# A change to a kernel

A Trainium2 kernel in raw Bass. Each change is traced through the code before it is run; then its result is given, and at the end why.

## The inputs

From the reference program:

~~~python
D_MODEL = 1024
BATCH = 1
SEQ = 256
DEPTH = 1
MEM_LEN = 256
SSM_WIDTH = 512
SSM_GROUP = 16
SSM_GROUPS = SSM_WIDTH // SSM_GROUP
SSM_STATE = 64
DSA_HEADS = 8
DSA_HEAD_DIM = 64
IDX_HEADS = 4
IDX_DIM = 64
IDX_TOPK_MAX = 256
Q_BLOCK = 128
MEM_HEADS = 4
MEM_HEAD_DIM = 128
N_BRANCHES = 3
ROPE_THETA = 10000.0
N_GROUPS = 4
EXPERTS_PER_GROUP = 8
N_EXPERTS = N_GROUPS * EXPERTS_PER_GROUP
TOP_K_EXPERTS = 2
EXPERT_FF = 512
EPS = 1e-6
IN_SPLITS = (SSM_WIDTH, DSA_HEADS * DSA_HEAD_DIM, DSA_HEAD_DIM, DSA_HEAD_DIM, IDX_HEADS * IDX_DIM, IDX_DIM, IDX_HEADS, MEM_HEADS * MEM_HEAD_DIM, N_BRANCHES * D_MODEL)
IN_COLS = sum(IN_SPLITS)
F32 = jnp.float32
DEPTH_2 = 2
SWA_HEADS = 8
SWA_KV_HEADS = 2
SWA_HEAD_DIM = 64
SWA_WINDOW = 128
SWA_BLOCK = 128
GLA_HEADS = 4
GLA_DK = D_MODEL // 2 // GLA_HEADS
GLA_DV = D_MODEL // GLA_HEADS
GLA_GATE_RANK = 16
GLA_TAU = 16.0
GLA_CHUNK = 64
D_FF = 2816
SWA_Q_W = SWA_HEADS * SWA_HEAD_DIM
SWA_KV_W = SWA_KV_HEADS * SWA_HEAD_DIM
def setup_inputs(seed=0):
    out = dict(first_inputs(seed))
    for name, value in second_inputs(seed + 1).items():
        if name != "x":
            out[name + "_2"] = value
    return out
def setup_inputs(seed=0):
    import zlib
    import numpy as np
    out = dict(_drawn_inputs(seed))
    spreads = {}
    factors = {'g_mem': 2.828,
     'lam_re': 8.0,
     'g_q': 3.005,
     'g_k': 4.494,
     'g_qm': 4.674,
     'g_km': 3.171,
     'b_group': 3.103,
     'b_expert': 3.42,
     'ffn1_norm_2': 4.233,
     'mix_norm_2': 3.057,
     'swa_q_norm_2': 8.0,
     'swa_k_norm_2': 8.0,
     'swa_sinks_2': 4.661,
     'gla_gate_bias_2': 2.988,
     'gla_out_norm_2': 6.419,
     'ffn2_norm_2': 5.13}
    for name, (base, spread) in spreads.items():
        noise = np.random.default_rng([zlib.crc32(name.encode()), seed]).standard_normal(out[name].shape)
        drawn = base * np.exp(spread * noise) if base else spread * noise
        out[name] = __import__('jax').numpy.asarray(drawn.astype(out[name].dtype))
    for name, factor in factors.items():
        out[name] = (out[name] * factor).astype(out[name].dtype)
    return out
~~~

## The kernel

This version passes the check below. Parts that the changes do not touch are left out, as marked.

~~~python
from contextlib import ExitStack
import numpy as np
import concourse.bass as bass
from concourse import mybir
F32 = mybir.dt.float32
F32R = mybir.dt.float32r
BF16 = mybir.dt.bfloat16
I32 = mybir.dt.int32
ALU = mybir.AluOpType
ACT = mybir.ActivationFunctionType
AX = mybir.AxisListType.X
P = 128
D = 1024
KB = D // P
SEQ = 256
NT = SEQ // P
# ... lines 17 to 22 left out
SSM_TILES = 16
# ... lines 24 to 26 left out
SLOTS = 32
# ... lines 28 to 34 left out
GROUP_TILES = 4
PIECES = 2
# ... lines 37 to 51 left out
SCAN_PANELS = ("km", "vm", "kvi", "q", "qm")
SCAN_PIECES = [(n, kh, t) for n in SCAN_PANELS for kh in range(2) for t in range(2)]
PIECES_WAITING = {1: 2}
PRE_SPLIT = [("up", br, c) for br in ("ssm", "dsa", "mem") for c in range(2)] + [(("wo", c), kh) for c in range(2) for kh in range(2)]
# ... lines 56 to 59 left out
SIGNALS = ("meansq rstd rows gained turned_hi turned ssm_act ssm_vec ssm_params ssm_weights trig angle rope_angle "
           "rope_trig u_rows scanned rotated mixed gate_rows gelu_in gelu evacuated heads heads_turned values "
           "relued maxed exped probs probs_turned branch gates residual route_in route silu hidden "
           "hidden_turned masks places spots tables normed picked gathered gated "
# ... lines 64 to 99 left out
def gather_of(q):
    return q // GROUP_TILES + 1, q % GROUP_TILES // (GROUP_TILES // PIECES)
def has_gather(q):
    return q % (GROUP_TILES // PIECES) == 0 and gather_of(q)[0] < TILE_GROUPS
# ... lines 104 to 110 left out
def plan():
    units, shape, tiles = Order(), {}, Order()
    marks = {s: Order() for s in SIGNALS}
    banks, fills, bank_of = [Order() for _ in range(8)], [], {}
# ... lines 115 to 119 left out
        bank_of[name] = b
# ... lines 121 to 199 left out
    mark("values", "dsa")
    mark("relued", (0, 0), (0, 1), (1, 0), (1, 1))
    mark("branch", "ssm", ("dsa", 0), "ssm_rest", ("dsa", 1), ("mem", 0), ("mem", 1))
    for tag, pairs in (("dsa", 4), ("mem", 2)):
# ... lines 204 to 212 left out
    small_scores("dsa", 0, 4)
    small_probs("dsa", 0, 4)
    small_scores("dsa", 1, 4)
    small(("dsa", "O", 0))
# ... lines 217 to 219 left out
    small_probs("dsa", 1, 4)
    small_scores("mem", 0, 2)
    small_scores("mem", 1, 2)
    small(("dsa", "O", 1))
# ... lines 224 to 229 left out
    mark("gates", "ssm", "dsa", "mem")
    for i, br in enumerate(("ssm", "dsa", "mem")):
# ... lines 232 to 295 left out
    def tile_period(q):
        if has_gather(q):
            g, i = gather_of(q)
            fill(("G", g, i), 2 + i)
            mark("gathered", (g, i))
        if q + 1 < TILES:
            for half in range(2):
                tiles.event(("gu", q + 1, half))
# ... lines 304 to 316 left out
    for i in range(PIECES):
        fill(("G", 0, i), 2 + i)
        mark("gathered", (0, i))
    for half in range(2):
        tiles.event(("gu", 0, half))
# ... lines 322 to 382 left out
    for t in range(2):
        small(("A", t))
# ... lines 385 to 414 left out
def bass_hybrid_moe_then_swa_gla(nc, A, out):
    units, unit_shape, banks, bank_of, marks, tiles = plan()
    unit_names = list(units.at)
    PRE_UNITS = unit_names.index((("wo", 1), 1)) + 1
    with ExitStack() as ctx:
        def sbuf(name, shape, dt=F32):
            return ctx.enter_context(nc.sbuf_tensor(name, shape, dt))
        def semaphore(name):
            return ctx.enter_context(nc.semaphore(name))
# ... lines 424 to 446 left out
        xn = sbuf("xn", [P, NT, D])
# ... lines 448 to 452 left out
        posi = sbuf("posi", [P, 2], I32)
        ps = ctx.enter_context(nc.psum_tensor("ps", [P, 8, 512], F32))
# ... lines 455 to 501 left out
        head_rows = area(o, SEQ + 384 + 32)
# ... lines 503 to 509 left out
        cc = area(o, 2, SSM_TILES, 32); o += 1024
# ... lines 511 to 518 left out
        pos_row_i = area(o_kvi, SEQ).bitcast(I32)
        bn = area(o_q, 2, SSM_TILES, 32)
# ... lines 521 to 524 left out
        sc_a = xn[:, 0, 0:512].rearrange("p (a b) -> p a b", b=SEQ)
# ... lines 526 to 531 left out
        key_bias = xn[:, 1, 0:2 * SEQ].rearrange("p (t s) -> p t s", s=SEQ)
# ... lines 533 to 536 left out
        o_pT = o; probsT = area(o, 2, 8, P); o += 2048
# ... lines 538 to 542 left out
        scr1 = xn[:, 0, :]
# ... lines 544 to 553 left out
        packed_rows = [area(KB * P * i, KB, GROUP_TILES, SLOTS) for i in range(2)]
# ... lines 555 to 581 left out
        before = area(o, P); o += P
# ... lines 583 to 636 left out
        probs2 = xn[:, :, :].rearrange("p a (h s) -> p (a h) s", s=SEQ)
        etmp = xn[:, 0, :].rearrange("p (a b) -> p a b", b=SEQ)
        kuT = xn[:, 1, :].rearrange("p (a b) -> p a b", b=SEQ)
        h_full2 = area(o, KB, SEQ)
        sil2 = area(o + 2048, 2, 512)
        hid2 = area(o + 3072, 2, 512)
        end_rows = view_at("end_rows", [P, 2, 2, SEQ], at_W + 4 * o_gab, F32R)
        probs_of = [probs2, area(o_gab, 8, SEQ)]
        done = {s: semaphore(s) for s in SIGNALS}
        bank_filled = [semaphore(f"bank_filled{b}") for b in range(8)]
        bank_freed = [semaphore(f"bank_freed{b}") for b in range(8)]
        weights_loaded = [semaphore(f"weights_loaded{i}") for i in range(RAW)]
        hi_split = semaphore("hi_split")
        lo_split = semaphore("lo_split")
        unit_used = semaphore("unit_used")
        cast_loaded = [semaphore(f"cast_loaded{i}") for i in range(CAST_SLOTS)]
# ... lines 653 to 658 stand in the diff
        pre_hi = semaphore("pre_hi")
        pre_lo = semaphore("pre_lo")
        pre_loaded = [semaphore(f"pre_loaded{i}") for i in range(PRE_RAW)]
        expert_loaded = [semaphore(f"expert_loaded{i}") for i in range(RING)]
        expert_used = semaphore("expert_used")
        tables_loaded = semaphore("tables_loaded")
        first_loaded = [semaphore(f"first_loaded{i}") for i in range(2)]
        x_loaded = semaphore("x_loaded")
        mem_loaded = semaphore("mem_loaded")
        const_loaded = semaphore("const_loaded")
        rows_loaded = semaphore("rows_loaded")
        par_loaded = semaphore("par_loaded")
        b_loaded = semaphore("b_loaded")
        c_loaded = semaphore("c_loaded")
        pos_loaded = semaphore("pos_loaded")
        zeroed = semaphore("zeroed")
        block2_loaded = semaphore("block2_loaded")
        wgl_loaded = semaphore("wgl_loaded")
        stored = semaphore("stored")
        vector_step = semaphore("vector_step")
        scalar_step = semaphore("scalar_step")
        pool_step = semaphore("pool_step")
# ... lines 681 to 684 left out
            def nth(self, signal, event):
                return marks[signal].number(event, self.regs) + 1
            def fills(self, name):
                return banks[bank_of[name]].number(name, self.regs) + 1
            def psum(self, name):
                return ps[:, bank_of[name], :]
# ... lines 691 to 726 left out
        x_dram = A["x"].rearrange("a (t p) d -> p (a t) d", p=P)
        out_dram = out.rearrange("a (t p) d -> p (a t) d", p=P)
        def unit_source(name, regs):
# ... lines 730 to 733 left out
            if n0 in ("km", "vm"):
                return rows(A["w_mem_kv"][0], n1, 512 * (n0 == "vm"))
            if n0 in IN1 and len(name) == 2:
                return rows(A["w_in"][0], n1, IN1[n0][0])
            if n0 == "glu":
                return rows(A["w_glu"][0], 0, 0)
            if n0 == "up":
                return rows(A["w_up_" + n1][0], 0, 512 * name[2])
            if n0 in ("g", "u", "d"):
# ... lines 743 to 745 left out
                m = A["ffn" + tag[2] + {"g": "_w_gate_2", "u": "_w_up_2", "d": "_w_down_2"}[n0]][l]
# ... lines 747 to 756 left out
            if isinstance(n0, tuple):
                kind, c = n0
                if kind == "gate":
                    return rows(A["w_in"][0], n1, IN1["gate"][0] + 512 * c)
                if kind == "wo":
                    return rows(A["w_out"][0], n1, 512 * c)
                if kind == "wo2":
                    return rows(A["w_out_2"][regs["layer"]], n1, 512 * c)
                if kind == "pb":
                    return rows(A["w_proj_b_2"][regs["layer"]], n1, 512 * c)
                return rows(A["w_in_2"][regs["layer"]], n1, IN2[kind][0] + 512 * c)
            if n0 == "pa":
                return rows(A["w_proj_a_2"][regs["layer"]], 0, 512 * n1)
            return rows(A["w_in_2"][regs["layer"]], n1, IN2[n0][0])
# ... lines 771 to 784 left out
        def _(sp):
            E = Engine()
            sp.dma_start(x_sb[:, :, :], x_dram).then_inc(x_loaded, 16)
            def load(name):
                if E.regs:
                    sp.wait_ge(lo_split, E.unit_value(name) - (RAW - 1))
                sp.dma_start(E.raw_view(name), unit_source(name, E.regs)).then_inc(weights_loaded[E.raw_slot(name)], 16)
# ... lines 792 to 799 left out
            def pre_load(name):
                n0 = units.at[name][0]
                if n0 >= PRE_RAW:
                    sp.wait_ge(unit_used, n0 + 1 - PRE_RAW)
                sp.dma_start(E.pre_view(name), unit_source(name, {})).then_inc(pre_loaded[E.pre_slot(name)], 16)
# ... lines 805 to 807 left out
            def load_pair(n, halves, cond=None):
                if n < RING:
                    sp.wait_ge(unit_used, ring_freed_by[n])
                    if n == 2:
                        sp.wait_ge(done["rows"], marks["rows"].number(("m", 1, 1), {}) + 1)
                else:
                    sp.wait_ge(expert_used, n + 1 - RING)
                for at, src in zip(ring_at[n % RING], halves):
                    sp.dma_start(ring[n % RING][:, at:at + UNIT], src, cond=cond).then_inc(expert_loaded[n % RING], 16)
            def load_gate_up(q, e, cond=None, halves=range(2)):
                for half in halves:
                    src = [A[m][0][e, half * 512:half * 512 + 512, :].rearrange("(p k) n -> p (k n)", k=4)
                           for m in ("w_gate", "w_up")]
                    load_pair(E.pair_number(("gu", q, half)), src, cond)
            def load_down(q, e, cond=None):
# ... lines 823 to 831 stand in the diff
                sp.sem_inc(weights_loaded[i], 16 * len(range(i, PRE_UNITS + 2, RAW)))
            load_gate_up(0, 0, halves=(1,))
            load_gate_up(1, 1)
            load_down(0, 0)
            load_gate_up(2, FIXED_AT.index(2))
            late_expert, late_used = [None] * EXTRA_TILES, [None] * EXTRA_TILES
            def late_known(j):
                if j == 0:
                    sp.wait_ge(done["tables"], E.nth("tables", 0))
                late_expert[j] = sp.value_load(ex_i[0:1, j:j + 1], min_val=0, max_val=EXPERTS - 1)
                late_used[j] = sp.value_load(ex_i[0:1, 16 + j:17 + j], min_val=0, max_val=1)
            def expert_of(q):
# ... lines 844 to 852 left out
            sp.wait_ge(expert_used, E.pair_number(("gu", LAST, 1)) + 1)
            for l in range(LAYERS):
                E.regs["layer"] = l
                for i, name in enumerate(stretch_l1):
                    if l > 0:
                        load(name)
                    else:
                        sp.dma_start(first_raw[i], unit_source(name, E.regs)).then_inc(first_loaded[i], 16)
                if l == 0:
                    sp.wait_ge(expert_used, E.pair_number(("d", LAST - 1)) + 1)
# ... lines 863 to 867 left out
            sp.wait_ge(done["residual"], marks["residual"].n)
            sp.dma_start(out_dram, x_sb[:, :, :]).then_inc(stored, 16)
            sp.wait_ge(stored, 16)
        @block.tensor
        def _(pe):
# ... lines 873 to 961 left out
            def scan_piece(n, kh, t):
                lhs, name = m_full if n in ("km", "vm") else a_full, (n, kh)
# ... lines 964 to 968 left out
                if n == "km":
# ... lines 970 to 1038 left out
            def turn_rows(tag, src=xn):
# ... lines 1040 to 1067 left out
            pe.wait_ge(mem_loaded, 16)
            for hh in range(2):
                for t in range(2):
                    turn_part("mem", hh, t, xn)
# ... lines 1072 to 1080 left out
            def read_out(pair):
                tiles_ = (2 * pair, 2 * pair + 1)
                pe.wait_ge(done["rotated"], nth("rotated", tiles_[1]))
                terms = ((cc[:, 1], 0, 0), (cc_minus, 0, 1), (cc[:, 0], 1, 0), (cc[:, 1], 1, 1))
# ... lines 1085 to 1138 left out
            def up(br, c):
                pe.wait_ge(done["branch"], nth("branch", "ssm_rest" if br == "ssm" else (br, 1)))
                i = ("ssm", "dsa", "mem").index(br)
                rows_panel([("up", br, c)], [("up", br, c, t) for t in range(2)], (branch_hi[i], y_hi[:, i]))
            def dsa_scores(t):
                scores("dsa", t, 4, lambda h, t_: qT[64 * (h % 2):64 * (h % 2) + 64, h // 2, t_ * P:t_ * P + P],
                       lambda h: kT[64 * (h % 2):64 * (h % 2) + 64, 0, :])
            def dsa_attended(t):
                pe.wait_ge(done["values"], nth("values", "dsa"))
                attended("dsa", t, 4, lambda h, s_: vpad[:, s_, h % 2, :], probsT)
# ... lines 1149 to 1152 left out
            def mem_attended(t):
                attended("mem", t, 2, lambda h, s_: vm_sb[:, s_, h * P:h * P + P], probsT[:, :, 4 * t:4 * t + 4])
# ... lines 1155 to 1178 left out
            turn_probs("dsa", 0, 4, probs)
# ... lines 1180 to 1187 left out
            turn_probs("dsa", 1, 4, probs)
# ... lines 1189 to 1197 left out
            up("dsa", 0)
            mem_attended(1)
            up("dsa", 1)
# ... lines 1201 to 1294 left out
                return spare
            def gather(g, i):
                dst = bank(("G", g, i))
                for j in range(4):
                    kb = 4 * i + j
                    for t in range(2):
                        m = pe.matmul(dst[:, j * P:j * P + P], xn[:, t, kb * P:kb * P + P], pick[:, t, :],
                                      start=t == j == 0, stop=t == 1 and j == 3, skip_group_check=True)
                fill(m, ("G", g, i))
            def first_gather(i, t):
                dst = bank(("G", 0, i)) if t == 0 else ps[:, bank_of[("G", 0, i)], :]
                for j in range(4):
# ... lines 1307 to 1312 stand in the diff
                pe.wait_ge(expert_loaded[n % RING], n // RING * 32 + 32)
                return n % RING
# ... lines 1315 to 1325 stand in the diff
                            m = pe.matmul(dst[SLOTS * c:SLOTS * c + SLOTS, 0:SEQ].rearrange("p (a n) -> p a n", n=P), a, w,
                                          start=half == j == 0, stop=half == 1 and j == 3,
                                          skip_group_check=True, tile_position=(0, SLOTS * c))
                            if q not in (0, 2) and half == j == c == 0:
                                m.then_inc(expert_used, 1)
                    if half == 0:
                        m.then_inc(expert_used, 1)
                if 1 in halves:
                    fill(m, ("gu", q))
            def expert_down(q):
                dst = bank(("ey", q))
                slot = landed(E.pair_number(("d", q)))
# ... lines 1338 to 1360 left out
            def period(q, acc):
# ... lines 1362 to 1370 left out
                if q < LAST:
                    if (q + 1) % GROUP_TILES == 0:
                        pe.wait_ge(done["gathered"], nth("gathered", ((q + 1) // GROUP_TILES, PIECES - 1)))
                    expert_gate_up(q + 1)
# ... lines 1375 to 1382 left out
                    m = scatter(PAIRS - 1, acc, c)
                    if c == 1:
                        m.then_inc(done["scattered"], 1)
                    for t in range(2):
                        close(("moe", "acc", c, t), acc[t][c])
                keep_warm(spare, 1)
                turn_half("n1", 0, "residual", "moe")
                keep_warm(spare, 2)
            def experts():
                rows = route()
                pe.wait_ge(done["normed"], nth("normed", 1))
                pe.wait_ge(first_half_picked, 1)
# ... lines 1395 to 1402 stand in the diff
                for j in range(2):
                    for t in range(2):
                        m = pe.matmul(dst[:, 0:2 * TILES], slot_hot[:, t, j], tile_hot[:, t, j].rearrange("p a q -> p (a q)"),
                                      start=j == 0 and t == 0, stop=j == 1 and t == 1)
                fill(m, "slot_weights")
                expert_gate_up(0, (1,))
                expert_gate_up(1)
                pe.wait_ge(done["expert_turned"], nth("expert_turned", 0))
                expert_down(0)
                for j in range(2):
                    for t in range(2):
                        m = pe.matmul(rows[:, j * SEQ + t * P:j * SEQ + t * P + P],
# ... lines 1415 to 1463 left out
            for l in range(LAYERS):
# ... lines 1465 to 1540 left out
                for t in range(2):
                    dst = bank(("A", t))
# ... lines 1543 to 1545 left out
                    fill(m, ("A", t))
# ... lines 1547 to 1584 left out
                for c in range(2):
                    rows_panel([("pa", c)], [("pa", c, t) for t in range(2)], (y_hi[:, 0], y_lo[:, 0]))
                    turn_half("o", c, "rows", "o", xn)
                for c in range(2):
                    rows_panel(halves(("pb", c)), [("pb", c, t) for t in range(2)], fresh="o",
                               between=(lambda: turn_half("m2", 0, "rows", "m2", rb)) if c == 1 else None)
                for c in range(2):
                    rows_panel(halves(("wo2", c)), [("wo2", c, t) for t in range(2)], fresh="m2",
                               meanwhile=(lambda: turn_half("m2", 1, "rows", "m2", rb)) if c == 0 else None,
                               between=(lambda: turn_half("n3", 0, "residual", "wo2")) if c == 1 else None)
                glu("ff2", hid2, TAIL_FF, "n3", lambda: turn_half("n3", 1, "residual", "wo2"),
                    next_layer if l + 1 < LAYERS else None)
                del regs["layer"]
        @block.scalar
        def _(act):
            E = Engine(counts_steps=True)
# ... lines 1601 to 1613 stand in the diff
                    act.wait_ge(unit_used, E.unit_value(name) + (ahead - (SPLIT - 1)))
                act.wait_ge(weights_loaded[E.raw_slot(name, ahead)], (E.unit_value(name) + ahead) // RAW * 16 + 16)
                act.activation(E.hi_view(name, ahead), E.raw_view(name, ahead), ACT.Copy).then_inc(hi_split, 1)
            def hi1(name):
                n0 = PRE_SPLIT.index(name)
                earlier = PRE_SPLIT[n0 - RAW] if n0 >= RAW else CAST_UNITS[(7, 10, 11)[n0]]
                act.wait_ge(unit_used, E.unit_value(earlier) + 1)
                act.wait_ge(pre_loaded[E.pre_slot(name)], E.pre_loads(name))
                act.activation(E.pre_halves(name)[0], E.pre_view(name), ACT.Copy).then_inc(pre_hi, 1)
            def minus(name):
                n0 = units.at[name][0]
                hi_, lo_ = E.cast_halves(name)
# ... lines 1626 to 1628 left out
                act.activation(lo_, hi_.bitcast(F32), ACT.Copy, scale=-1.0).then_inc(negated, 1)
            def copy_out(name, signal_event, dst, src=None, func=ACT.Copy, scale=1.0, signal="evacuated"):
# ... lines 1631 to 1636 left out
                if signal_event is not None:
                    act.sem_inc(done[signal], 1)
# ... lines 1639 to 1653 left out
            def turned_hi(tag, full=None, to=a_hi, parts=range(2)):
                for hh in parts:
                    for t in range(2):
# ... lines 1657 to 1664 left out
                        act.activation(to[at], src, ACT.Copy).then_inc(done["turned_hi"], 1)
# ... lines 1666 to 1690 left out
            act.wait_ge(c_loaded, 16)
            act.activation(cc[:, 1], cc[:, 1], ACT.Copy, scale=-1.0).then_inc(scalar_step, 1)
            act.wait_ge(scalar_step, step.next())
            tables(0)
            act.wait_ge(mem_loaded, 16)
            stats("mem", xn, junk_mem)
            act.wait_ge(done["ssm_params"], nth("ssm_params", "b"))
            act.activation(cc_minus, cc[:, 0], ACT.Copy, scale=-1.0).then_inc(scalar_step, 1)
# ... lines 1699 to 1701 left out
            for i, (n, dst, w) in enumerate((("km", km_sb, 512), ("vm", vm_sb, 512), ("kvi", kvi, 452), ("q", q_sb, 512),
# ... lines 1703 to 1705 left out
                for t in range(2):
                    copy_out((n, t), (n, t), dst[:, t, 0:w], lambda p_: p_[:, 0:w],
                             scale=r_of["mem" if n in ("km", "vm") else "x"][:, t:t + 1])
                if i in (1, 2):
                    tables(1 + i)
                if i == 1:
                    act.wait_ge(unit_used, E.unit_value(("vm", 1)) + 1)
                    act.wait_ge(done["turned"], nth("turned", ("x", 1, 1)))
                    act.activation(g_hi, a_full[:, :, :], ACT.Copy).then_inc(done["gate_rows"], 1)
                    act.wait_ge(done["gate_rows"], nth("gate_rows", "hi"))
                    act.activation(g_lo[:, :, :], g_hi.bitcast(F32), ACT.Copy, scale=-1.0).then_inc(gate_rows_negated, 1)
# ... lines 1717 to 1751 left out
            for t in range(2):
                for p in range(2):
# ... lines 1754 to 1757 left out
                    act.sem_inc(done["relued"], 1)
            minus((("gate", 2), 1))
            for h in range(2):
# ... lines 1761 to 1764 left out
                act.sem_inc(done["evacuated"], 1)
# ... lines 1766 to 1779 left out
                    if h == n - 1:
                        ins.then_inc(done["exped"], 1)
                        act.wait_ge(done["exped"], nth("exped", (tag, t)))
                    else:
                        ins.then_inc(scalar_step, 1)
                        act.wait_ge(scalar_step, step.next())
            def probs_out(tag, t, pairs, pT):
                for p in range(pairs):
                    act.wait_ge(bank_filled[bank_of[(tag, "PT", t, p)]], fills((tag, "PT", t, p)))
                    p_ = psum((tag, "PT", t, p)).rearrange("p (h s q) -> p s h q", h=2, s=2)
                    act.activation(pT[:, :, 2 * p:2 * p + 2, :], p_, ACT.Copy).then_inc(bank_freed[bank_of[(tag, "PT", t, p)]], 1)
                    act.wait_ge(bank_freed[bank_of[(tag, "PT", t, p)]], fills((tag, "PT", t, p)))
                    act.sem_inc(done["probs_turned"], 1)
# ... lines 1793 to 1800 stand in the diff
            def attended_hi(tag, t, slot):
                name = (tag, "O", t)
                act.wait_ge(bank_filled[bank_of[name]], fills(name))
                act.activation(branch_hi[slot][:, :, t * P:t * P + P], psum(name).rearrange("p (i s) -> p i s", s=P), ACT.Copy)\
                    .then_inc(branch_rounded, 1)
            attended_hi("dsa", 0, 1)
            act.wait_ge(done["branch"], nth("branch", "ssm"))
            act.wait_ge(unit_used, E.unit_value((("gate", 4), 1)) + 1)
            act.activation(branch_hi[0], y_full[:, 0], ACT.Copy).then_inc(branch_rounded, 1)
            for t in range(2):
                ts_ = slice(t * P, t * P + P)
                turned_out(("mqT", t), qT[:, :, ts_])
# ... lines 1813 to 1815 left out
            probs_out("dsa", 1, 4, probsT)
# ... lines 1817 to 1819 left out
            def sigmoids(br):
                i = ("ssm", "dsa", "mem").index(br)
# ... lines 1822 to 1824 left out
            attended_hi("dsa", 1, 1)
            probs_out("mem", 0, 2, probsT[:, :, 0:4])
            hi1(("up", "dsa", 0))
            sigmoids("dsa")
            hi1(("up", "dsa", 1))
            attended_hi("mem", 0, 2)
            probs_out("mem", 1, 2, probsT[:, :, 4:8])
# ... lines 1832 to 1837 left out
            act.dma_start(iota, A["head_rows"][0:SEQ].partition_broadcast(P)).then_inc(tables_loaded, 16)
# ... lines 1839 to 1853 left out
            act.sem_inc(done["rstd"], 1)
            def silu(k, dst, w, prior, r):
                for t in range(2):
# ... lines 1857 to 1862 left out
                    act.sem_inc(done["silu"], 1)
# ... lines 1864 to 1877 left out
            def output_rounded(q, c):
                r, h = c // 2, c % 2
                rows, _ = quad_rows(r, h, q)
                act.activation(out_parts[q // 2 % 2][rows, r, SEQ * h:SEQ * h + SEQ], psum(("ey", q))[rows, 0:SEQ], ACT.Copy)\
                    .then_inc(done["out_hi"], 1)
                act.wait_ge(done["out_hi"], nth("out_hi", (q, c)))
            def gathered_copy(g, i):
                name = ("G", g, i)
                act.wait_ge(bank_filled[bank_of[name]], fills(name))
                act.activation(packed_rows[g % 2][:, 4 * i:4 * i + 4].rearrange("p k q s -> p (k q s)"), psum(name), ACT.Copy)\
                    .then_inc(bank_freed[bank_of[name]], 1)
                act.wait_ge(bank_freed[bank_of[name]], fills(name))
                act.sem_inc(done["gathered"], 1)
            def period(q):
                if has_gather(q) and q > 0:
                    gathered_copy(*gather_of(q))
                if q + 1 < TILES and q > 0:
                    gated(q + 1)
                if q >= 4 and q % 2 == 0:
                    act.wait_ge(done["scattered"], nth("scattered", (q - 4) // 2))
                act.wait_ge(bank_filled[bank_of[("ey", q)]], fills(("ey", q)))
                for c in range(SIDES):
                    output_rounded(q, c)
                if q == 0:
                    gathered_copy(*gather_of(q))
            def experts():
# ... lines 1904 to 1911 stand in the diff
                for q in range(TILES):
                    period(q)
                act.wait_ge(expert_used, 3 * TILES)
            def first_up(tag, part):
                regs[tag] = 0
                hi(("u", (tag, "loop"), part))
                del regs[tag]
            def glu(tag, dst, tail, r):
                L = (tag, "loop")
                first_up(tag, 1)
                silu((tag, "first"), dst, 512, None, r)
                for i in range(trips_of(tag)):
# ... lines 1924 to 1936 left out
                for t in range(2):
# ... lines 1938 to 1944 left out
                    else:
                        ins.then_inc(bank_freed[bank_of[(*K, "g", 0)]], 1)
                        act.wait_ge(bank_freed[bank_of[(*K, "g", 0)]], fills((*K, "g", 0)))
                        act.sem_inc(done["silu"], 1)
# ... lines 1949 to 1953 left out
            for l in range(LAYERS):
# ... lines 1955 to 1973 left out
                act.dma_start(wgl[0:16, :], A["gla_w_gate_2"][l]).then_inc(wgl_loaded, 16)
# ... lines 1975 to 2003 left out
                def wide(n, c, dst, func=ACT.Copy):
# ... lines 2005 to 2021 left out
                def probs_out(t):
                    for p in range(2 + 2 * t):
                        act.wait_ge(bank_filled[bank_of[("swa", "PT", t, p)]], fills(("swa", "PT", t, p)))
                        p_, turned_ = psum(("swa", "PT", t, p)), probsT2[:, :, 2 * p:2 * p + 2, :]
                        if t == 0:
                            p_, turned_ = p_.rearrange("p (h q) -> p h q", h=4), probsT2[:, 0, 4 * p:4 * p + 4, :]
                        else:
                            p_ = p_.rearrange("p (h s q) -> p s h q", h=2, s=2)
                        act.activation(turned_, p_, ACT.Copy)\
                            .then_inc(bank_freed[bank_of[("swa", "PT", t, p)]], 1)
                        act.wait_ge(bank_freed[bank_of[("swa", "PT", t, p)]], fills(("swa", "PT", t, p)))
                        act.sem_inc(done["probs_turned"], 1)
# ... lines 2034 to 2037 left out
                probs_out(0)
# ... lines 2039 to 2049 left out
                probs_out(1)
# ... lines 2051 to 2080 left out
                for t in range(2):
                    for hp in range(2):
                        copy_out(("ob", t, hp), ("ob", t, hp), xn[:, t, hp * 512:hp * 512 + 512])
                for t in range(2):
                    for h in range(4):
                        ins = act.activation(glrT, xn[:, t, h * SEQ:h * SEQ + SEQ], ACT.Square,
# ... lines 2087 to 2119 left out
        def _(dve):
# ... lines 2121 to 2135 left out
            def turned(tag, g=None, full=None, to=(a_hi, a_lo), parts=range(2), between=None, gains=True, rests=True):
# ... lines 2137 to 2142 left out
                for hh in parts:
                    for t in range(2 if gains else 0):
# ... lines 2145 to 2147 left out
                        if g is not None:
# ... lines 2149 to 2151 left out
                            dve.sem_inc(done["gained"], 1)
                        else:
# ... lines 2154 to 2157 left out
                            dve.sem_inc(done["turned"], 1)
# ... lines 2159 to 2163 left out
            dve.sem_inc(lo_split, PRE_UNITS + 2)
            def turned_full(tag, to):
                for hh in range(2):
                    for t in range(2):
# ... lines 2168 to 2173 left out
                        dve.sem_inc(done["turned"], 1)
# ... lines 2175 to 2177 left out
            dve.wait_ge(rows_loaded, 16)
# ... lines 2179 to 2262 left out
            for h in range(2):
# ... lines 2264 to 2268 left out
                dve.sem_inc(done["u_rows"], 1)
            turned_full("mem", m_full)
            dve.wait_ge(pos_loaded, 32)
            dve.tensor_copy(pos_row, pos_row_i).then_inc(vector_step, 1)
            dve.wait_ge(vector_step, step.next())
            dve.tensor_copy(pos_col, posi[:, :]).then_inc(vector_step, 1)
# ... lines 2275 to 2367 left out
            for h in range(2):
                dve.wait_ge(bank_filled[bank_of[("y", h)]], fills(("y", h)))
                p_ = psum(("y", h))
                for j in range(2):
                    ins = stt(out=y_g[:, 2 * h + j], in0=u_f[:, 2 * h + j], scalar=d_skip[:, 2 * h + j:2 * h + j + 1],
                              in1=p_[:, j * SEQ:j * SEQ + SEQ], op0=ALU.mult, op1=ALU.add)
                    if j == 1:
                        ins.then_inc(bank_freed[bank_of[("y", h)]], 1)
                        dve.wait_ge(bank_freed[bank_of[("y", h)]], fills(("y", h)))
                        dve.sem_inc(done["gelu_in"], 1)
# ... lines 2378 to 2401 left out
            def padded_values():
# ... lines 2403 to 2408 left out
                dve.wait_ge(done["values"], nth("values", "dsa"))
# ... lines 2410 to 2466 left out
            def attended(tag, t, slot, rounded):
# ... lines 2468 to 2473 left out
                dve.sem_inc(done["branch"], 1)
            def weighted_up(i, c):
                br = ("ssm", "dsa", "mem")[i]
                dve.wait_ge(done["gates"], nth("gates", br))
                for t in range(2):
                    dve.wait_ge(bank_filled[bank_of[("up", br, c, t)]], fills(("up", br, c, t)))
                    p_ = psum(("up", br, c, t))
                    dst, g_ = xn[:, t, c * 512:c * 512 + 512], gates1[:, t, 2 * i + c, :]
# ... lines 2482 to 2500 left out
            row_maxima("dsa", 0, 4, 0.125, key_bias, probs, 0)
            selected(1)
            normalised("dsa", 0, 4, probs, 0)
            memory_heads()
            row_maxima("dsa", 1, 4, 0.125, key_bias, probs, 0)
            normalised("dsa", 1, 4, probs, 0)
            attended("dsa", 0, 1, 1)
# ... lines 2508 to 2515 left out
            attended("dsa", 1, 1, 3)
            lo1(("up", "dsa", 0))
            weighted_up(0, 1)
            lo1(("up", "dsa", 1))
# ... lines 2520 to 2561 left out
            def residual(tag_of, event, scale=None, parts=range(2)):
                for c in parts:
                    for t in range(2):
# ... lines 2565 to 2573 left out
                        dve.sem_inc(done["residual"], 1)
            def gained_columns(hh):
                for t in range(2):
# ... lines 2577 to 2582 left out
                    dve.sem_inc(done["gained"], 1)
            def gained_rows(c, t):
                part = slice(512 * c, 512 * c + 512)
                ins = tt(xn[:, t, part].rearrange("p (k s) -> p k s", k=4), by_part(x_sb[:, t, part]),
# ... lines 2587 to 2593 left out
            def residual_part(c, t):
# ... lines 2595 to 2598 left out
                dve.sem_inc(done["residual"], 1)
# ... lines 2600 to 2609 left out
            def hidden(k, dst, gate_, w, weight):
                for t in range(2):
# ... lines 2612 to 2617 left out
                    dve.sem_inc(done["hidden"], 1)
            def hidden_turned(k, nb):
                for t in range(2):
# ... lines 2621 to 2625 left out
                    dve.sem_inc(done["hidden_turned"], 1)
            def hidden_end(k, dst, gate_, w, weight):
# ... lines 2628 to 2637 left out
                dve.sem_inc(done["hidden"], 1)
            def hidden_end_turned(k, nb):
# ... lines 2640 to 2645 left out
                dve.sem_inc(done["hidden_turned"], 1)
            def route():
# ... lines 2648 to 2656 left out
                G, Lx = rt[:, :, 0:4], rt[:, :, 4:36]
                first_group = area(o_rts + 64 + 2, 2, 1)
                dve.tensor_reduce(rts(1, 1), G, AX, ALU.max).then_inc(vector_step, 1)
                dve.wait_ge(vector_step, step.next())
                tt(rts(2, 4), G, bc(rts(1, 1), 4), ALU.is_equal).then_inc(vector_step, 1)
# ... lines 2662 to 2691 left out
                tt(rts(0, 4), G, bc(rts(1, 1), 4), ALU.subtract).then_inc(done["route_in"], 1)
# ... lines 2693 to 2851 left out
            def output_rest(q, c):
# ... lines 2853 to 2861 left out
                else:
# ... lines 2863 to 2865 left out
                    dve.sem_inc(done["out_split"], 1)
            def period(q):
# ... lines 2868 to 2875 left out
                if has_pick(q):
                    g = q // GROUP_TILES + 2
                    dve.wait_ge(bank_filled[bank_of[("G", g - 1, PIECES - 1)]], fills(("G", g - 1, PIECES - 1)))
# ... lines 2879 to 2883 left out
            def experts():
# ... lines 2885 to 2891 left out
                dve.wait_ge(bank_filled[bank_of[("G", 0, PIECES - 1)]], fills(("G", 0, PIECES - 1)))
# ... lines 2893 to 2933 left out
            for l in range(LAYERS):
# ... lines 2935 to 2954 left out
                scr, scrb = scr2, xn[:, 1, :]
# ... lines 2956 to 2962 left out
                dve.sem_inc(done["meansq"], 1)
# ... lines 2964 to 2992 left out
                def columns(n, dst):
# ... lines 2994 to 2999 left out
                    dve.sem_inc(done["columns"], 1)
# ... lines 3001 to 3013 left out
                dve.sem_inc(done["columns"], 1)
# ... lines 3015 to 3042 left out
                def attended(t):
# ... lines 3044 to 3049 left out
                    dve.sem_inc(done["branch"], 1)
# ... lines 3051 to 3096 left out
                for t in range(2):
                    dve.wait_ge(bank_filled[bank_of[("A", t)]], fills(("A", t)))
                    p_ = psum(("A", t)).rearrange("p (h s) -> p h s", s=P)
                    tt(am[:, t], p_, gla_mask.unsqueeze(1).broadcast_to([P, 4, P]), ALU.mult).then_inc(bank_freed[bank_of[("A", t)]], 1)
                    dve.wait_ge(bank_freed[bank_of[("A", t)]], fills(("A", t)))
                    dve.sem_inc(done["masked"], 1)
                lo((("rb", 0), 1))
                for c in range(3):
# ... lines 3105 to 3120 left out
                    dve.sem_inc(done["state"], 1)
# ... lines 3122 to 3125 left out
                for hh in range(2):
                    for t in range(2):
                        dve.wait_ge(done["evacuated"], nth("evacuated", ("rb", hh, t)))
                        for h in (2 * hh, 2 * hh + 1):
                            o_h = xn[:, t, h * SEQ:h * SEQ + SEQ]
# ... lines 3131 to 3184 left out
        def _(pool):
# ... lines 3186 to 3189 left out
            pool.wait_ge(b_loaded, 16)
            f_re, f_im = (par[:, i].unsqueeze(2).broadcast_to([P, SSM_TILES, 32]) for i in (4, 5))
            b_t = area(o_scan + 1024, SSM_TILES, 32)
            pool.tensor_tensor(bsc[:, 0], bn[:, 0], f_re, ALU.mult).then_inc(pool_step, 1)
            pool.wait_ge(pool_step, step.next())
            pool.tensor_tensor(b_t, bn[:, 1], f_im, ALU.mult).then_inc(pool_step, 1)
# ... lines 3196 to 3198 left out
            pool.tensor_tensor(bsc[:, 1], bn[:, 1], f_re, ALU.mult).then_inc(pool_step, 1)
            pool.wait_ge(pool_step, step.next())
            pool.tensor_tensor(b_t, bn[:, 0], f_im, ALU.mult).then_inc(pool_step, 1)
# ... lines 3202 to 3209 left out
            def add_raw(j):
                name = CAST_UNITS[j]
                pool.wait_ge(negated, j + 1)
                pool.dma_start(E.cast_halves(name)[1], unit_source(name, {}), accum_op=ALU.add)\
                    .then_inc(rest_loaded[E.pre_slot(name)], 16)
            for j in range(CAST_SLOTS - 1):
                cast_load(j)
            for T in range(SSM_TILES):
# ... lines 3218 to 3221 left out
                if T in (9, 11, 13):
                    add_raw((T - 9) // 2)
                pool.wait_ge(done["scanned"], nth("scanned", T))
                s_ = s_rot[:, T % 2]
                cosb, sinb = (x_[:, T:T + 1, :].broadcast_to([P, 2, SEQ]) for x_ in (cos_t, sin_t))
                if T >= 3:
                    pool.wait_ge(done["mixed"], nth("mixed", T - 3))
                pool.tensor_tensor(s_outs[T % 3][:, 0], s_, sinb, ALU.mult).then_inc(pool_step, 1)
                pool.wait_ge(pool_step, step.next())
                pool.tensor_tensor(s_outs[T % 3][:, 1], s_, cosb, ALU.mult).then_inc(done["rotated"], 1)
                pool.wait_ge(done["rotated"], nth("rotated", T))
            pool.wait_ge(gate_rows_rest, 16)
            pool.wait_ge(unit_used, E.unit_value(("qm", 1)) + 1)
            cast_load(CAST_SLOTS - 1)
# ... lines 3236 to 3244 stand in the diff
            pool.dma_start(reset, A["reset"].partition_broadcast(P)).then_inc(block2_loaded, 16)
            pool.dma_start(gla_mask, A["gla_mask"]).then_inc(block2_loaded, 16)
_PACKED = ("g_mem", "g_mix", "g_ffn", "ffn1_norm_2", "mix_norm_2", "ffn2_norm_2", "gla_out_norm_2", "swa_q_norm_2",
           "swa_k_norm_2", "swa_sinks_2", "gla_gate_bias_2", "d_skip", "w_group", "w_expert", "b_group", "b_expert",
           "g_q", "g_k", "g_qm", "g_km", "log_dt", "lam_re", "lam_im", "b_re", "b_im", "c_re", "c_im")
def shape_constants():
    pos = np.arange(SEQ, dtype=np.float32)
    ang = (pos[:, None] * _inv_freq()[None, :]).astype(np.float32)
    cos, sin = np.cos(ang), np.sin(ang)
    q, k = np.arange(SEQ)[:, None], np.arange(SEQ)[None, :]
    s, t = np.arange(P)[:, None], np.arange(P)[None, :]
    return {
# ... lines 3257 to 3263 left out
def packed_inputs(a):
# ... lines 3265 to 3286 left out
    return {
        "packed": np.concatenate(packed, axis=1).astype(np.float32),
        "ssm_params": np.concatenate([states(dt), states(a["lam_re"]), states(a["lam_im"])], axis=1),
        "ssm_b": np.concatenate([state_rows(a["b_re"]), state_rows(a["b_im"])], axis=1),
        "ssm_c": np.concatenate([state_rows(a[n].transpose(0, 1, 3, 2)) for n in ("c_re", "c_im")], axis=1),
        "head_rows": np.concatenate([np.arange(SEQ, dtype=np.float32), a["g_q"][0], a["g_k"][0], a["g_qm"][0],
# ... lines 3293 to 3309 left out
~~~

## The check

Each version is built for the chip and then run in the instruction-level simulator with its race detector on. The run must end, and the outputs must be finite and agree with the reference within bounds. A version can fail by a data race, a semaphore race, a deadlock, NaN or inf, wrong values, a read of memory that it has not written, or a refusal by the build. The simulator fills memory that was never written with NaN and refuses most reads of bytes that still belong to an earlier tile. The race detector takes semaphore waits and drains, with what follows from them, as order. Queue order serves between TensorE's matmuls and transposes, except in the row-tile case below; on another engine it does not order a compute instruction's write after an earlier compute instruction's read, whatever the distance. It also counts as data races, when nothing orders them, two engines on one PSUM bank and 32-partition quadrant, reads included; two matmuls from different row tiles of one tiling mode into one bank and quadrant; and two Pool instructions in which different Q7 cores both read or both write the same 16 partitions, the cores being counted from each operand's start partition. A wait on an engine's compute instruction covers its earlier compute instructions. Most reads of SBUF or PSUM bytes last written under another tensor's name are refused, padding included.

## Change 1, to the kernel above

~~~diff
--- before.py
+++ after.py
@@ -653,6 +653,8 @@
         rest_loaded = [semaphore(f"rest_loaded{i}") for i in range(PRE_RAW)]
         negated = semaphore("negated")
         first_half_picked = semaphore("first_half_picked")
+        half_gathered = semaphore("half_gathered")
+        half_copied = semaphore("half_copied")
         branch_rounded = semaphore("branch_rounded")
         gate_rows_negated = semaphore("gate_rows_negated")
         gate_rows_rest = semaphore("gate_rows_rest")
@@ -823,9 +825,21 @@
                 rows = A["w_down"][0][e, :, :].rearrange("(p k) n -> p k n", k=SIDES)
                 src = [rows[:, 2 * half:2 * half + 2, :].rearrange("p k n -> p (k n)") for half in range(2)]
                 load_pair(E.pair_number(("d", q)), src, cond)
+            def small_loads(name):
+                if name == ("u", 0):
+                    sp.dma_start(head_rows, A["head_rows"].partition_broadcast(P)).then_inc(rows_loaded, 16)
+                if name == ("u", 1):
+                    sp.dma_start(cc.rearrange("p a t c -> p (a t c)"), A["ssm_c"]).then_inc(c_loaded, 16)
+                    sp.dma_start(bn.rearrange("p a t c -> p (a t c)"), A["ssm_b"]).then_inc(b_loaded, 16)
+                    sp.dma_start(xn[:, :, :], A["mem"].rearrange("a (t p) d -> p (a t) d", p=P)).then_inc(mem_loaded, 16)
+                if name == ("km", 0):
+                    with nc.allow_non_contiguous_dma(reason="positions as a column"):
+                        sp.dma_start(posi[:, :], A["positions"].rearrange("a (t p) -> p (a t)", p=P)).then_inc(pos_loaded, 16)
+                    sp.dma_start(pos_row_i, A["positions"][0].partition_broadcast(P)).then_inc(pos_loaded, 16)
             for name in stretch1:
                 if name not in CAST_UNITS:
                     pre_load(name)
+                small_loads(name)
                 if units.at[name][0] + 1 == gates_used + PRE_RAW:
                     load_gate_up(0, 0, halves=(0,))
             for i in range(RAW):
@@ -1307,6 +1321,8 @@
                     kb = 4 * i + j
                     m = pe.matmul(dst[:, j * P:j * P + P], xn[:, t, kb * P:kb * P + P], pick[:, t, :],
                                   start=t == j == 0, stop=t == 1 and j == 3, skip_group_check=True)
+                    if i == 0 and t == 1 and j == 1:
+                        m.then_inc(half_gathered, 1)
                 if t == 1:
                     fill(m, ("G", 0, i))
             def landed(n):
@@ -1315,11 +1331,15 @@
             def expert_gate_up(q, halves=range(2)):
                 dst = bank(("gu", q)) if 0 in halves else ps[:, bank_of[("gu", q)], :]
                 for half in halves:
-                    if q == 0:
-                        pe.wait_ge(done["gathered"], nth("gathered", (0, half)))
+                    if q == 0 and half == 0:
+                        pe.wait_ge(half_copied, 1)
+                    if q == 0 and half == 1:
+                        pe.wait_ge(done["gathered"], nth("gathered", (0, 1)))
                     slot = landed(E.pair_number(("gu", q, half)))
                     row = ring_gap[slot] + UNIT
                     for j in range(4):
+                        if q == half == 0 and j == 2:
+                            pe.wait_ge(done["gathered"], nth("gathered", (0, 0)))
                         a = packed_rows[q // GROUP_TILES % 2][:, 4 * half + j, SLOTS_OF[q] % GROUP_TILES, :]
                         for c in range(SIDES):
                             w = bass.AP(ring[slot][:, 0:1].tensor, 512 * j + P * c, [[row, P], [ring_gap[slot], 2], [1, P]])
@@ -1395,8 +1415,8 @@
                 first_gather(0, 0)
                 pe.wait_ge(done["picked"], nth("picked", 0))
                 first_gather(0, 1)
+                expert_gate_up(0, (0,))
                 first_gather(1, 0)
-                expert_gate_up(0, (0,))
                 first_gather(1, 1)
                 pe.wait_ge(done["spots"], nth("spots", 0))
                 dst = bank("slot_weights")
@@ -1601,13 +1621,6 @@
             nth, regs, step, fills, psum = E.nth, E.regs, E.step, E.fills, E.psum
             act.dma_start(C[:, 0:packed], A["packed"]).then_inc(const_loaded, 16)
             act.dma_start(par[:, 0:3], A["ssm_params"].rearrange("p (a t) -> p a t", a=3)).then_inc(par_loaded, 16)
-            act.dma_start(head_rows, A["head_rows"].partition_broadcast(P)).then_inc(rows_loaded, 16)
-            with nc.allow_non_contiguous_dma(reason="positions as a column"):
-                act.dma_start(posi[:, :], A["positions"].rearrange("a (t p) -> p (a t)", p=P)).then_inc(pos_loaded, 16)
-            act.dma_start(pos_row_i, A["positions"][0].partition_broadcast(P)).then_inc(pos_loaded, 16)
-            act.dma_start(bn.rearrange("p a t c -> p (a t c)"), A["ssm_b"]).then_inc(b_loaded, 16)
-            act.dma_start(xn[:, :, :], A["mem"].rearrange("a (t p) d -> p (a t) d", p=P)).then_inc(mem_loaded, 16)
-            act.dma_start(cc.rearrange("p a t c -> p (a t c)"), A["ssm_c"]).then_inc(c_loaded, 16)
             act.sem_inc(hi_split, PRE_UNITS + 2)
             def hi(name, ahead=0):
                 if regs:
@@ -1793,8 +1806,8 @@
             exponentials("dsa", 0, probs, 0, 8)
             minus((("gate", 4), 1))
             minus((("gate", 5), 0))
+            probs_out("dsa", 0, 4, probsT)
             gate(3)
-            probs_out("dsa", 0, 4, probsT)
             minus((("gate", 5), 1))
             exponentials("dsa", 1, probs, 0, 8)
             gate(4)
@@ -1904,8 +1917,17 @@
                 route()
                 act.activation(sil_e[:, 0:1], rts(4, 1)[:, 0], ACT.Silu).then_inc(scalar_step, 1)
                 act.wait_ge(scalar_step, step.next())
-                for i in range(PIECES):
-                    gathered_copy(0, i)
+                name = ("G", 0, 0)
+                act.wait_ge(half_gathered, 1)
+                act.activation(packed_rows[0][:, 0:2].rearrange("p k q s -> p (k q s)"), psum(name)[:, 0:2 * P], ACT.Copy)\
+                    .then_inc(half_copied, 1)
+                act.wait_ge(bank_filled[bank_of[name]], fills(name))
+                act.activation(packed_rows[0][:, 2:4].rearrange("p k q s -> p (k q s)"), psum(name)[:, 2 * P:4 * P], ACT.Copy)\
+                    .then_inc(bank_freed[bank_of[name]], 1)
+                act.wait_ge(bank_freed[bank_of[name]], fills(name))
+                act.wait_ge(half_copied, 1)
+                act.sem_inc(done["gathered"], 1)
+                gathered_copy(0, 1)
                 act.wait_ge(bank_freed[bank_of["slot_weights"]], fills("slot_weights"))
                 gated(0)
                 gated(1)
@@ -3236,9 +3258,12 @@
             add_raw(3)
             cast_load(CAST_SLOTS)
             for j in range(4, len(CAST_UNITS)):
+                if j in (6, 7):
+                    add_raw(j)
                 if j + 2 < len(CAST_UNITS):
                     cast_load(j + 2)
-                add_raw(j)
+                if j not in (6, 7):
+                    add_raw(j)
             pool.wait_ge(done["residual"], nth("residual", ("moe", 1, 1)))
             pool.dma_start(rope2, A["rope2"].rearrange("(t p) (a d) -> p t a d", p=P, d=64)).then_inc(block2_loaded, 16)
             pool.dma_start(swa_bias, A["swa_bias"].rearrange("(t p) s -> p t s", p=P)).then_inc(block2_loaded, 16)
~~~

### Trace

1. The diff, hunk by hunk.
- H1: two new semaphores, `half_gathered` and `half_copied`.
- H2: `small_loads(name)` on SP issues the DMAs into `head_rows`, `cc`, `bn`, `xn` (mem), `posi` and `pos_row_i`, after `pre_load` of `("u", 0)`, `("u", 1)`, `("km", 0)`. Semaphores: `rows_loaded`, `c_loaded`, `b_loaded`, `mem_loaded`, `pos_loaded`.
- H3: in `first_gather`, the matmul with i=0, t=1, j=1 increments `half_gathered`. PSUM bank of `("G", 0, 0)`.
- H4: `expert_gate_up(0)` waits on `half_copied` at half 0, on `gathered (0,0)` at j=2 of half 0, and on `gathered (0,1)` at half 1.
- H5: `expert_gate_up(0, (0,))` moves ahead of `first_gather(1, 0)`.
- H6: the six DMAs of H2 leave the ScalarE queue.
- H7: `probs_out("dsa", 0, 4, probsT)` moves ahead of `gate(3)` on ScalarE.
- H8: ScalarE copies bank `("G", 0, 0)` into `packed_rows[0]` in two halves, columns 0:256 and 256:512.
- H9: on Pool, `add_raw(j)` precedes `cast_load(j + 2)` for j = 6, 7.

2. H1. The Trainium skill ("Trainium Kernel Development and Optimization") gives 256 semaphores per core. The `SIGNALS` list is partly left out, so the total cannot be formed. The printed names come to fewer than the 256 on the core, of which some are reserved, and two more is small growth.

3. H2 and H6, the moved loads. The removed lines carried no waits, so none go with them. Each semaphore keeps its count: `pos_loaded` gets 2 × 16 = 32, matching `dve.wait_ge(pos_loaded, 32)`. The others get 16 each, matching `pe.wait_ge(mem_loaded, 16)`, `act.wait_ge(mem_loaded, 16)`, `act.wait_ge(c_loaded, 16)`, `pool.wait_ge(b_loaded, 16)` and `dve.wait_ge(rows_loaded, 16)`.
Can SP stall before a load that the stall itself needs? `pre_load` waits only `if n0 >= PRE_RAW`, on `unit_used >= n0 + 1 - PRE_RAW`. The `km` unit reads `m_full`, which needs mem, and mem is issued at `("u", 1)`, which must come before `("km", 0)` in `stretch1`. The unit order, `PRE_RAW` and `stretch1` are left out.
Do later loads overwrite live bytes? `pos_row_i = area(o_kvi, SEQ)` and `bn = area(o_q, ...)` alias the `kvi` and `q` areas. Their later writers are ScalarE `copy_out` calls, and the waits that order those are partly left out. This step gives no finding from printed lines.

4. H3, the TensorE side of bank `("G", 0, 0)`. `plan` has `fill(("G", 0, i), 2 + i)`, so i=0 is bank 2. `dst` is `ps[:, 2, :]`, 512 fp32 columns, one 2 KiB bank. The stationary operand `xn[:, t, kb*P:kb*P+P]` has 128 columns, so each matmul writes partitions 0..127, all four quadrants.
- `first_gather(0, 0)`: j=0..3 write columns 0:128, 128:256, 256:384, 384:512, with `start` at j=0 only.
- `first_gather(0, 1)`, j=0: accumulates into 0:128.
- j=1: accumulates into 128:256, and `half_gathered` becomes 1 on completion.
- j=2: accumulates into 256:384, with no wait in front of it.
- j=3: accumulates into 384:512, then `fill` raises `bank_filled[2]`.
The j=1 matmul carries a single increment, since `fill` attaches to j=3. No `pe.wait_ge` stands between j=1 and j=3.

5. H8, the ScalarE side. The first new copy is
`act.wait_ge(half_gathered, 1)` followed by `act.activation(packed_rows[0][:, 0:2]..., psum(name)[:, 0:2 * P], ACT.Copy)`.
Shapes: `packed_rows` is `[KB, GROUP_TILES, SLOTS]` = [8, 4, 32]. Two k rows give 2 × 128 = 256 columns, equal to `2 * P`. A ScalarE read of fp32 PSUM is legal.
Are the bytes complete? The wait on the j=1 matmul covers the earlier matmuls, so columns 0:256 hold both t terms. The data dependency closes on that wait.
Is the bank free of TensorE while it is read? The copy reads bank 2 on partitions 0..127. It is ordered after matmul (t=1, j=1) only. The wait `act.wait_ge(bank_filled[bank_of[name]], fills(name))` comes after this first copy, so it orders only the second copy.
In the other direction, TensorE first waits on `half_copied` in `expert_gate_up(0, (0,))`, which is issued after j=2 and j=3. The earlier ScalarE waits printed (`scalar_step`) concern ScalarE itself. Anything inside the left-out `route()` that waited for the j=3 matmul would make `half_gathered` pointless, and the printed lines show no such wait.
So matmuls j=2 and j=3, writing bank 2 columns 256:512, are unordered with the ScalarE read of bank 2 columns 0:256, on the same quadrants. The Trainium skill ("PSUM — Partial Sum Buffer") states that a different address in the same bank and quadrant still collides, and that guards must go by bank and quadrant rather than by address. The check counts two engines on one bank and quadrant as a data race. This is a PSUM bank conflict, and no schedule orders it.

6. H8, the rest. The second copy reads columns 256:512 after `bank_filled[2]`, into `packed_rows[0][:, 2:4]`, and increments `bank_freed[2]` once, as `gathered_copy` did. `act.wait_ge(bank_freed[bank_of[name]], fills(name))` and `act.wait_ge(half_copied, 1)` precede `act.sem_inc(done["gathered"], 1)`, so `gathered (0,0)` covers both copies. `gathered_copy(0, 1)` adds the second increment, and the count of two agrees with the two `mark("gathered", (0, i))`. Each new semaphore has one increment and waits for 1, so no other increment can meet those waits.

7. H4, reads of `packed_rows[0]`. For half 0, j=0,1 read k=0,1 behind `half_copied`, and j=2,3 read k=2,3 behind `gathered (0,0)`. For half 1, k=4..7 are read behind `gathered (0,1)`. The test `q == half == 0 and j == 2` fires once. Every read has its writer waited for.

8. H5, a cycle? `expert_gate_up(0, (0,))` needs `half_copied` and `gathered (0,0)`. Both come from ScalarE copies that depend on `first_gather(0, 1)`, already issued. ScalarE reaches `gathered_copy(0, 1)` afterwards and waits for `first_gather(1, 1)`, which TensorE issues next. `landed` waits for `load_gate_up(0, 0, halves=(0,))`, issued inside the SP loop over `stretch1`. The bank of `("gu", 0)` is assigned in left-out lines. The printed waits form no loop.

9. H7. `probs_out("dsa", 0, ...)` waits on the four `PT` fills from `turn_probs("dsa", 0, 4, probs)`. A hang needs TensorE to wait on something `gate(3)` frees before those fills. The body of `gate` and the TensorE order around it are left out, as are the earlier users of the `probsT` area.

10. H9. `add_raw(j)` waits `negated >= j + 1`, raised by ScalarE `minus`. That call works on `cast_halves(name)` of unit j, which `cast_load(j)` issued two trips earlier (j=6 at trip 4, j=7 at trip 5). Moving `add_raw(j)` ahead of `cast_load(j + 2)` keeps it after its own cast load. Each `add_raw` still runs once per j. The waits inside `cast_load` are left out.

11. Weighing. Steps 3, 9 and 10 rest partly on left-out lines and yield no printed fault, though a hang there would be met earlier. Step 5 is certain on every schedule: the ScalarE read `psum(name)[:, 0:2 * P]` waits only on `half_gathered`, while matmuls t=1, j=2 and j=3 write the same bank and quadrants with nothing ordering them. The forecast is that the race detector reports this PSUM bank conflict as a data race.

Verdict before the run: it fails with a data race (chance of passing: 4 in 100).

### Result

The version failed with a data race.

~~~text
PsumBankConflict: PSUM bank conflict (core 0): Activation READ(ps) and the earlier PE WRITE(ps) both use PSUM bank 2, partitions 0-31, and nothing orders them: the earlier instruction is PE instruction #1042 and engine Activation is only synchronized with PE instructions through #1040.
Prior Instruction I-2962 :  PE Matmult out=[dt.float32@ps_set+1408:[[4096, 128], [1, 128]]] in=[dt.float32@pick_65_set+128:[[256, 128], [1, 128]], dt.float32@xn_set+1408:[[2048, 128], [1, 128]]] start_tensor_calc=False stop_tensor_calc=True tile_size=(128, 128) tile_position=(0, 0)  update:S[bank_filled2]++1
Current Instruction I-12971 : ACT Activation wait:S[half_gathered]>=1 out=[dt.float32@W_set:[[19304, 128], [1, 256]]] in=[dt.float32@ps_set+1024:[[4096, 128], [1, 256]], 0, 1, 0] func=ActivationFunctionType.Copy  update:S[half_copied]++1
~~~

## Trying a fix

Step 5 found this: PE #1042 is the t=1, j=3 matmul, at `ps_set+1408` with `bank_filled2`, while `half_gathered` orders Activation only through #1040, j=1. The first copy must wait for `bank_filled`; stalling j=2 instead would read an open accumulation group.

~~~diff
--- before.py
+++ after.py
@@ -654,5 +654,4 @@
         negated = semaphore("negated")
         first_half_picked = semaphore("first_half_picked")
-        half_gathered = semaphore("half_gathered")
         half_copied = semaphore("half_copied")
         branch_rounded = semaphore("branch_rounded")
@@ -1322,6 +1321,4 @@
                     m = pe.matmul(dst[:, j * P:j * P + P], xn[:, t, kb * P:kb * P + P], pick[:, t, :],
                                   start=t == j == 0, stop=t == 1 and j == 3, skip_group_check=True)
-                    if i == 0 and t == 1 and j == 1:
-                        m.then_inc(half_gathered, 1)
                 if t == 1:
                     fill(m, ("G", 0, i))
@@ -1919,8 +1916,7 @@
                 act.wait_ge(scalar_step, step.next())
                 name = ("G", 0, 0)
-                act.wait_ge(half_gathered, 1)
+                act.wait_ge(bank_filled[bank_of[name]], fills(name))
                 act.activation(packed_rows[0][:, 0:2].rearrange("p k q s -> p (k q s)"), psum(name)[:, 0:2 * P], ACT.Copy)\
                     .then_inc(half_copied, 1)
-                act.wait_ge(bank_filled[bank_of[name]], fills(name))
                 act.activation(packed_rows[0][:, 2:4].rearrange("p k q s -> p (k q s)"), psum(name)[:, 2 * P:4 * P], ACT.Copy)\
                     .then_inc(bank_freed[bank_of[name]], 1)
~~~

Both copies now follow the j=3 matmul, so TensorE has finished with bank 2 before ScalarE reads it. The split copy, the earlier `expert_gate_up(0, (0,))` and the moved loads remain. `fill` precedes the TensorE wait on `half_copied`, so no cycle appears, and no wait names the removed semaphore. The run had already reached this copy, so the moved loads, `probs_out` and `add_raw` are likely sound; a fault hidden later in the experts is the remaining risk. Chance of passing: 90 in 100.

The patched version passed the check.

The run confirms that waiting for `bank_filled` before the first copy cures the fault; the patched version was not run on a chip. The early read after j=1 is given up; the split copy, `half_copied` and the earlier `expert_gate_up(0, (0,))` stay. The try's "must" was too strong. A TensorE wait on `half_copied` before j=2 was another place, not run here: the Trainium skill ("PSUM — Partial Sum Buffer") allows a synchronised read inside an open group, and columns 0:256 are complete after j=1. No other hunk was tested alone.

## Why change 1 failed

The deciding rule comes from the check, the message and the PSUM page named in step 5: two engines on one bank and quadrant collide even at different addresses. Before the change, `act.wait_ge(bank_filled[bank_of[name]], fills(name))` in `gathered_copy` stood ahead of the read.

A chip would be harmed too if the accesses overlap: that page reports `PSUM_COLLISION`, status 1004, and wrong data for colliding reads (not run on a chip).

The trace in hindsight. Step 5 decided it, on the bank and column arithmetic of step 4, and both hold. The message names j=3; j=2, PE #1041, lies past #1040 too, so it is as unordered with the read, and it is not reported.

Steps 2, 3, 8, 9 and 10 rested partly on left-out lines, as did step 5's remark on `route()`; the message settles that remark. The patched version keeps the moved loads, the earlier `expert_gate_up(0, (0,))`, the `probs_out` move and the `add_raw` order, and it passed, so steps 3, 8, 9 and 10 close for the simulator. No second fault showed.

To carry over. When a change splits a PSUM evacuation so that part of a bank is read early, check that every matmul that writes that bank and quadrant, including those to other columns, is ordered with the read: before it by the reader's wait, or after it by a TensorE wait on the reader.
